# A change to a kernel

A Trainium2 kernel in raw Bass. Each change is traced through the code before it is run; then its result is given, and at the end why.

## The inputs

From the reference program:

~~~python
D_MODEL = 1024
BATCH = 1
SEQ = 256
DEPTH = 2
DEC_BATCH = 8
DEC_SEQ = 1
PAST_LEN = 1024
PAGE_SIZE = 128
N_MIXERS = 2
N_SSM_LAYERS = (DEPTH + 1) // 2
N_ATTN_LAYERS = DEPTH // 2
EPS = 1e-6
SSM_EXPAND = 2
SSM_D_INNER = SSM_EXPAND * D_MODEL
SSM_HEAD_DIM = 64
SSM_HEADS = SSM_D_INNER // SSM_HEAD_DIM
SSM_GROUPS = 4
SSM_HEADS_PER_GROUP = SSM_HEADS // SSM_GROUPS
SSM_D_STATE = 128
CONV_WIDTH = 4
SSD_CHUNK = 128
SSM_CONV_DIM = SSM_D_INNER + 2 * SSM_GROUPS * SSM_D_STATE
SSM_IN_DIM = SSM_D_INNER + SSM_CONV_DIM + SSM_HEADS
DT_MIN = 0.001
DT_MAX = 0.1
ATTN_PATTERNS = ((128, 1), (512, 4), (2048, 16))
N_ATTN_GROUPS = len(ATTN_PATTERNS)
ATTN_HEAD_DIM = 64
ATTN_HEADS = D_MODEL // ATTN_HEAD_DIM
ATTN_WIDTH = ATTN_HEADS * ATTN_HEAD_DIM
ATTN_BLOCK = 128
ATTN_SCALE = ATTN_HEAD_DIM ** -0.5
N_EXPERT_GROUPS = 4
EXPERTS_PER_GROUP = 8
TOP_K_INNER = 2
D_EXPERT = 512
kernel_name = 'hybrid_ssd_dilated_swa_hmoe_step'
~~~

The reference program's inputs, by name, type and shape:

~~~text
x_prompt: float32 [1, 256, 1024]
x_sample: float32 [8, 1, 1024]
state_conv: float32 [1, 8, 3, 3072]
state_ssm: float32 [1, 8, 32, 64, 128]
cache_kv_w128: float32 [1, 8, 128, 2, 16, 64]
cache_kv_w512: float32 [1, 8, 512, 2, 16, 64]
cache_kv_w2048: float32 [1, 8, 1024, 2, 16, 64]
norm_mix: float32 [2, 1024]
norm_ffn: float32 [2, 1024]
norm_final: float32 [1024]
ssm_in_proj: float32 [1, 1024, 5152]
ssm_conv_w: float32 [1, 4, 3072]
ssm_conv_b: float32 [1, 3072]
ssm_dt_bias: float32 [1, 32]
ssm_a_log: float32 [1, 32]
ssm_d: float32 [1, 32]
ssm_norm: float32 [1, 2048]
ssm_out_proj: float32 [1, 2048, 1024]
attn_qkv: float32 [1, 1024, 9216]
attn_out: float32 [1, 1024, 1024]
moe_route_group: float32 [2, 1024, 4]
moe_route_expert: float32 [2, 4, 1024, 8]
moe_w_gate_up: float32 [2, 4, 8, 1024, 1024]
moe_w_down: float32 [2, 4, 8, 512, 1024]
~~~

## The kernel

This version passes the check below. Parts that the changes do not touch are left out, as marked.

~~~python
from contextlib import ExitStack
import concourse.bass as bass
from concourse import mybir
ALU = mybir.AluOpType
ACT = mybir.ActivationFunctionType
F32 = mybir.dt.float32
I32 = mybir.dt.int32
AX = mybir.AxisListType.X
P = 128
D = 1024
DT = D // P
TP = 256
NS = 8
T = TP + NS
ROWS = (P, P, NS)
EPS = 1e-6
DI = 2 * D
HD = 64
SH = DI // HD
SG = 4
N = 128
CD = DI + 2 * SG * N
CW = 4
CT = CD // P
XT_TILES = DI // P
TPG = XT_TILES // SG
IN_DIM = DI + CD + SH
PADW = CW - 1
SAMP0 = PADW + TP
# ... lines 30 to 35 stand in the diff
NGRP = len(PATTERNS)
KEYS = [min(w, PAST) // dil for w, dil in PATTERNS]
SCALE = HD ** -0.5
NEG = -1.0e30
EG = 4
# ... lines 41 to 43 left out
SLOTS = 64
# ... lines 45 to 54 left out
def bass_hybrid_step(nc, a, outs):
    (y_p, y_s, conv_p, conv_s, ssm_p, ssm_s, kv0_p, kv0_s, kv1_p, kv1_s, kv2_p, kv2_s) = outs
    kv_p = (kv0_p, kv1_p, kv2_p)
    kv_s = (kv0_s, kv1_s, kv2_s)
    caches = (a["cache_kv_w128"], a["cache_kv_w512"], a["cache_kv_w2048"])
    with ExitStack() as ctx:
        ctx.enter_context(nc.allow_non_contiguous_dma("short per-head vectors"))
        def sb(name, shape, dt=F32):
            return ctx.enter_context(nc.sbuf_tensor(name, shape, dt))
        def sem(name):
            return ctx.enter_context(nc.semaphore(name))
        ring = sb("ring", [P, RING, CH])
        X = sb("X", [P, 3, D])
        hT = sb("hT", [P, DT, T])
        ident = sb("ident", [P, P])
        upper = sb("upper", [P, P])
        strict = sb("strict", [P, P])
        ones = sb("ones", [P, P])
# ... lines 73 to 84 left out
        bank = [ctx.enter_context(nc.psum_tensor(f"bank{i}", [P, 512], F32)) for i in range(8)]
        class Area:
            def __init__(self, at=0):
                self.at = at
            def __call__(self, *shape):
                n = 1
                for s in shape:
                    n *= s
                v = arena[:, self.at:self.at + n]
                self.at += n
                assert self.at <= ARENA, self.at
                if len(shape) == 2:
                    return v.rearrange("p (a b) -> p a b", b=shape[1])
                if len(shape) == 3:
                    return v.rearrange("p (a b c) -> p a b c", b=shape[1], c=shape[2])
                if len(shape) == 4:
                    return v.rearrange("p (a b c d) -> p a b c d", b=shape[1], c=shape[2], d=shape[3])
                return v
# ... lines 103 to 109 left out
        conv_out = m(CT, T)
# ... lines 111 to 114 left out
        dA_tok = m(3, SH)
        cs_tok = m(2, SH)
        w_tok = m(2, SH)
        b_tok = m(2, SG * N)
        d_col = m(16)
        head_v = m(8)
        d_row = m(16)
        dAe = m(XT_TILES, NS)
        ysum = m(T)
        after_vec = m.at
# ... lines 125 to 132 left out
        xdt = m(2, TPG * P)
        xw = m(2, TPG * P)
        seg = m(2, 512)
        cbm = m(3, P)
# ... lines 137 to 149 stand in the diff
        cwrow = m(P)
        m = Area(0)
        xn_m = m(3, D)
        csr = m(CD)
# ... lines 154 to 175 left out
        gfin = m(D)
# ... lines 177 to 179 left out
        yT = qT
        V_in = Area(m.at)(2, NGRP, D)
# ... lines 182 to 187 left out
        mask = m(NGRP, 3 * P)
# ... lines 189 to 192 left out
        prod = m(NGRP, DT * NS)
        vTs = m(NGRP, DT * NS)
        O_st = m(5, 2, AH)
        M_, Mn, L_, al, rs = (O_st[:, i, :, :] for i in range(5))
# ... lines 197 to 202 stand in the diff
        y_s1 = K_in.rearrange("p a n -> p (a n)")[:, 1152:1344].rearrange("p (g c) -> p g c", g=NGRP)
        y_s2 = K_in.rearrange("p a n -> p (a n)")[:, 1344:1408]
        same = K_in.rearrange("p a n -> p (a n)")[:, 1408:1536]
        loads = [[sem(f"weights{l}_landed{i}") for i in range(RING)] for l in range(2)]
# ... lines 207 to 213 stand in the diff
        s_achain = sem("scalar_step")
# ... lines 215 to 222 left out
        n_xn = sem("norm_rows")
# ... lines 224 to 241 left out
        s_tkv = sem("scan_tokens_ready")
# ... lines 243 to 246 left out
        s_csb = sem("cs_broadcast")
        s_seg = sem("segments")
        s_dec = sem("decays")
        s_M = sem("scores_ready")
        s_yp = sem("scan_products")
        s_E = sem("offset_decay")
        s_y = sem("scan_rows")
        s_Sp = sem("state_products")
        s_S1 = sem("state_copied")
        s_So = sem("state_ready")
        s_Sst = [sem(f"state_stored{i}") for i in range(2)]
        s_dtk = sem("decode_rows_pe")
        s_dcv = sem("decode_rows_ready")
# ... lines 260 to 268 stand in the diff
        s_zs = sem("z_silu")
# ... lines 270 to 275 left out
        s_ot = sem("out_transposed")
# ... lines 277 to 280 left out
        m_ex = sem("router_exps")
# ... lines 282 to 288 stand in the diff
                self.cm = sem(f"shares_built{l}")
# ... lines 290 to 310 left out
        kvst = sem("kv_stored")
        h_s = sem("head_scores")
        h_m = sem("head_masked")
# ... lines 314 to 318 left out
        h_o = sem("head_output")
# ... lines 320 to 323 left out
        c_p = sem("sample_softmax_pe")
        c_v = sem("sample_softmax_vector")
# ... lines 326 to 340 stand in the diff
        def _(sp):
            def chunk_used(n):
                if n < 6:
# ... lines 344 to 349 stand in the diff
                dn = a["moe_w_down"][l].rearrange("g e (k p) n -> (g e) p k n", p=P)
                def chunk(j, pair, e):
                    slot = (MOE_SLOT[l] + j) % RING
                    half = slice((j // 2) * DE, (j // 2 + 1) * DE)
                    if j < 4:
                        sp.wait_ge(s.gu, pair * 2 + (j // 2 + 1))
                        src = gu[bass.ds(e + j % 2, 1), :, :, half]
                    else:
                        sp.wait_ge(s.dn, pair * 2 + (j - 3))
                        src = dn[bass.ds(e + (j - 4), 1)]
# ... lines 360 to 365 stand in the diff
                with sp.Fori(0, rounds) as r:
                    with sp.Fori(1, PAIRS) as q:
                        for j in range(6):
                            chunk(j, r * PAIRS + q, q * 2)
                    with sp.If(r + 1 < rounds):
                        for j in range(6):
# ... lines 372 to 379 stand in the diff
                    c = in_cols[n]
                    src = w_in[:, :, c:c + 512]
                    dst = ring[:, n % RING, :].rearrange("p (k n) -> p k n", k=DT)
                else:
                    c = (n - 10) * 256
# ... lines 385 to 390 stand in the diff
            for n in range(ATT_CHUNKS):
                slot = (STREAM_SLOT[1] + n) % RING
                if n < RING:
                    free = moes[0].gu if n < 4 else moes[0].dn
                    sp.wait_ge(free, rounds * NE + 1 + (n // 2 if n < 4 else n - 4))
                else:
                    sp.wait_ge(q_p, 4 * (n - RING + 1))
                if n < ATT_CHUNKS - 2:
                    g, j = n // 6, n % 6
                    c = (3 * g + 2 - j // 2) * D + (j % 2) * 512
                    src = qkv[:, :, c:c + 512]
                else:
                    c = (n - ATT_CHUNKS + 2) * 512
# ... lines 404 to 410 stand in the diff
        @block.gpsimd
        def _(pool):
            steps = [0]
            def link(ins):
                steps[0] += 1
                ins.then_inc(s_pchain, 1)
                pool.wait_ge(s_pchain, steps[0])
            def router_weights(l):
                pool.wait_ge(s_xa, 12 * l + 6)
                pool.dma_start(wr[:, :, 0:EG],
                               a["moe_route_group"][l].rearrange("(k p) g -> p k g", p=P)).then_inc(m_wr, 16)
# ... lines 422 to 438 stand in the diff
            pool.affine_select(out=ident[:, :], in_=ones[:, :], compare_op=ALU.is_equal, fill=0.0, base=0,
                               pattern=[[-1, P]], channel_multiplier=1).then_inc(s_const, 1)
            pool.affine_select(out=upper[:, :], in_=ones[:, :], compare_op=ALU.is_ge, fill=0.0, base=0,
                               pattern=[[1, P]], channel_multiplier=-1).then_inc(s_const, 1)
            pool.affine_select(out=strict[:, :], in_=ones[:, :], compare_op=ALU.is_gt, fill=0.0, base=0,
                               pattern=[[1, P]], channel_multiplier=-1).then_inc(s_const, 1)
            link(pool.affine_select(out=half[:, :], in_=ones[0:2, :], compare_op=ALU.is_ge, fill=0.0, base=0,
                                    pattern=[[1, P]], channel_multiplier=-HD))
            pool.affine_select(out=half[:, :], in_=half[:, :], compare_op=ALU.is_ge, fill=0.0, base=HD - 1,
                               pattern=[[-1, P]], channel_multiplier=HD).then_inc(s_const, 1)
            pool.iota(slot_no[:, :], [[1, SLOTS]], base=0, channel_multiplier=0,
                      allow_small_or_imprecise_dtypes=True).then_inc(s_const, 1)
# ... lines 451 to 456 left out
            for i, ct in enumerate(tile_order):
# ... lines 458 to 465 left out
                pool.tensor_copy(newc[:, ct, 0:PADW], raws[:, i % RAWS, TP:TP + PADW]).then_inc(s_nc, 1)
# ... lines 467 to 471 left out
            for t in range(XT_TILES):
                pool.wait_ge(s_So, t + 1)
                pool.dma_start(ssm_p[0, 0, 2 * t:2 * t + 2].rearrange("h p n -> (h p) n"),
# ... lines 475 to 499 stand in the diff
                link(pool.memset(mask[:, g, :], 0.0))
                for c0, c1, base in ((0, P, 0), (P, 3 * P, P)):
                    v_ = mask[:, g, c0:c1]
                    link(pool.affine_select(out=v_, in_=v_, compare_op=ALU.is_ge, fill=NEG, base=base,
                                            pattern=[[-1, c1 - c0]], channel_multiplier=1))
                    if g == 0:
                        link(pool.affine_select(out=v_, in_=v_, compare_op=ALU.is_ge, fill=NEG, base=P - base,
# ... lines 507 to 515 stand in the diff
                    n = KEYS[g]
                    if u >= 2:
                        pool.wait_ge(k_r, u - 1)
                    pool.dma_start(K_in[0:n, u % 2, :], cache_rows(g, b, 0)).then_inc(k_l[u % 2], 16)
            for g in range(NGRP):
# ... lines 521 to 524 left out
                pool.dma_start(kv_p[g][0, 0].rearrange("(c p) w h d -> p c (w h d)", p=P),
                               KV[:, lo:2, :, :].rearrange("p c w d -> p c (w d)")).then_inc(kvst, 16)
# ... lines 527 to 542 stand in the diff
                return pe.transpose(out, in_, ident[0:in_.shape[0], 0:in_.shape[0]])
            def norm(k, xn):
                pe.wait_ge(n_xn, 3 * (k + 1))
# ... lines 546 to 551 left out
            def moe(l):
# ... lines 553 to 640 left out
                for t, r in enumerate(ROWS):
                    for q in range(2):
                        j = 2 * t + q
                        if j >= 2:
# ... lines 645 to 658 stand in the diff
                    ct = 12 * q + c
                    mm = transpose(bank[5 + q][:, c * w:(c + 1) * w], csr[0:w, ct * P:(ct + 1) * P])
# ... lines 661 to 688 left out
            pe.wait_ge(s_tkv, 4)
# ... lines 690 to 696 left out
            for c in range(2):
# ... lines 698 to 703 stand in the diff
                    pe.wait_ge(s_So, TPG * g)
                for c in range(2):
                    for j in range(TPG):
                        mm = transpose(bank[6 + c][:, j * P:(j + 1) * P], conv_out[:, TPG * g + j, c * P:(c + 1) * P])
                    mm.then_inc(s_xtp, 1)
                pe.wait_ge(s_xdt, 2 * g + 2)
                Bg, Cg = conv_out[:, 16 + g, :], conv_out[:, 20 + g, :]
                for j, (cj, ci) in enumerate(((0, 0), (1, 1), (0, 1))):
                    mm = pe.matmul(bank[6][:, j * P:(j + 1) * P], Bg[:, cj * P:(cj + 1) * P], Cg[:, ci * P:(ci + 1) * P],
                                   start=True, stop=True)
# ... lines 714 to 729 stand in the diff
                    else:
                        pe.wait_ge(s_y, t - 1)
                    for h in range(2):
                        pe.matmul(yb[h * HD:(h + 1) * HD, 3 * P:4 * P],
# ... lines 734 to 944 left out
            mm.then_inc(c_p, 1)
            pe.wait_ge(c_v, 6 + NGRP)
            at = 0
            for g in range(NGRP):
                transpose(bank[6][0:KEYS[g], g * P:(g + 1) * P], p_s[:, at:at + KEYS[g]])
                mm = pe.matmul(bank[2][:, g * DT * NS:(g + 1) * DT * NS], PHp[:, g, :], fold[:, :],
                               start=True, stop=True)
                at += KEYS[g]
# ... lines 953 to 968 stand in the diff
# ... lines 969 to 989 left out
        def _(act):
# ... lines 991 to 999 left out
            def moe(l):
# ... lines 1001 to 1008 left out
                with act.Fori(0, rounds * PAIRS) as it:
# ... lines 1010 to 1016 left out
                    act.activation(CmT[:, :], bank[1][:, 0:T], ACT.Copy).then_inc(s.cpt, 1)
# ... lines 1018 to 1020 left out
# ... lines 1021 to 1029 stand in the diff
            act.wait_ge(s_dte, 1)
            act.activation(spt[0:SH, 2, :], spt[0:SH, 1, :], ACT.Exp, scale=-1.0).then_inc(s_dtz, 1)
            for i in range(CT + 2):
                if i < CT:
# ... lines 1034 to 1040 left out
                    act.activation(raws[:, i % RAWS, PADW:PADW + TP], b[:, 0:TP], ACT.Copy).then_inc(s_raw, 1)
# ... lines 1042 to 1055 left out
                act.activation(newr[0:11, q % 2, :], bank[5 + q % 2][0:11, :], ACT.Copy).then_inc(s_nrw, 1)
# ... lines 1057 to 1064 stand in the diff
                    act.wait_ge(s_y, t - 1)
                act.activation(Et[:, t % 2, :], bank[4 + t % 2][:, 3 * P:4 * P], ACT.Exp).then_inc(s_E, 1)
# ... lines 1067 to 1069 left out
                act.activation(hout[:, t % 2, :], bank[7][:, N:2 * N], ACT.Copy).then_inc(s_S1, 1)
            act.wait_ge(s_dtk, 2)
            act.activation(dAe[:, :, :], bank[4][:, 0:XT_TILES * NS].rearrange("p (t b) -> p t b", b=NS),
                           ACT.Exp).then_inc(s_dcv, 1)
# ... lines 1074 to 1196 left out
        def _(v):
            steps = [0]
            def link(ins):
                steps[0] += 1
                ins.then_inc(s_chain, 1)
                v.wait_ge(s_chain, steps[0])
# ... lines 1203 to 1227 left out
            def moe(l):
# ... lines 1229 to 1290 left out
                def slots(col):
                    for t in range(3):
                        ins = v.tensor_tensor(Pm[:, t, :, :], slot_no[:, :].unsqueeze(1).to_broadcast([P, 2, SLOTS]),
                                              bc(rk[:, t, col].unsqueeze(2), 2, SLOTS), ALU.is_equal)
                    ins.then_inc(s.peq, 1)
                def shares(col):
                    for t in range(3):
                        ins = v.tensor_tensor(Cm[:, t, :, :], Pm[:, t, :, :],
# ... lines 1299 to 1305 left out
                def add(n):
# ... lines 1307 to 1313 left out
                with v.Fori(0, rounds * PAIRS) as it:
# ... lines 1315 to 1321 left out
                    add(it)
                    tokens(it + 1)
                add(rounds * PAIRS)
                v.wait_ge(s.acc, rounds * (8 * PAIRS) + 9)
# ... lines 1326 to 1332 stand in the diff
            norm(0, xn_m, gmix(0))
# ... lines 1334 to 1355 left out
            for i, ct in enumerate(tile_order):
# ... lines 1357 to 1362 left out
                for w in range(1, CW):
                    c = cwcol[:, w * CT + ct:w * CT + ct + 1]
                    ins = v.scalar_tensor_tensor(out=acc, in0=r[:, w:w + CONV], scalar=c, in1=acc,
# ... lines 1366 to 1371 left out
            v.tensor_copy(dt_tok[:, 0:2, :], bt[:, 0, 0:2, :]).then_inc(s_tkv, 1)
            v.tensor_copy(dt_tok[0:NS, 2, :], bt[0:NS, 0, 2, :]).then_inc(s_tkv, 1)
            v.tensor_copy(dA_tok[:, 0:2, :], bt[:, 1, 0:2, :]).then_inc(s_tkv, 1)
            v.tensor_copy(dA_tok[0:NS, 2, :], bt[0:NS, 1, 2, :]).then_inc(s_tkv, 1)
# ... lines 1376 to 1378 left out
            v.tensor_tensor(w_tok[:, :, :], bt[:, :, 1, :], cs_tok[:, :, :], ALU.subtract).then_inc(s_tkv, 1)
            v.wait_ge(s_tk, 3)
            for c in range(2):
                v.tensor_copy(b_tok[:, c, :], bank[2 + c][:, :]).then_inc(s_tkv, 1)
            v.memset(ysum[:, 0:4], 0.0).then_inc(s_tkv, 1)
            v.wait_ge(s_achain, 1)
# ... lines 1385 to 1392 stand in the diff
                    v.wait_ge(s_xtp, 2 * g + c + 1)
                    xv = xdt[:, c, :].rearrange("p (h d) -> p h d", d=HD)
                    link(v.tensor_tensor(xv, bank[6 + c][:, :].rearrange("p (h d) -> p h d", d=HD),
                                         dt_tok[:, c, hs].unsqueeze(2).to_broadcast([P, 2 * TPG, HD]), ALU.mult))
# ... lines 1397 to 1400 left out
                for j in range(2):
                    v.tensor_tensor(cbm[:, j, :], bank[6][:, j * P:(j + 1) * P], upper[:, :], ALU.mult).then_inc(s_cbm, 1)
# ... lines 1403 to 1431 stand in the diff
            v.wait_ge(s_dcv, 3)
            eye8 = ident[0:NS, 0:NS].unsqueeze(2).to_broadcast([NS, NS, N])
            def rows_to_diagonal(j, g):
                r = sb_rows[0:NS, j * 512 + g * N:j * 512 + (g + 1) * N].unsqueeze(1).to_broadcast([NS, NS, N])
                v.tensor_tensor(diagm[0:NS, :, :], r, eye8, ALU.mult).then_inc(s_cbp, 1)
            for t in range(XT_TILES):
                g = t // TPG
                if t % TPG == 0:
                    if g >= 1:
                        v.wait_ge(s_op, 2 * t)
# ... lines 1442 to 1448 left out
                    for q in range(2):
# ... lines 1450 to 1468 stand in the diff
            for t in range(XT_TILES):
                v.tensor_tensor(conv_out[:, t, :], conv_out[:, t, :], zT[:, t, :], ALU.mult).then_inc(s_g, 1)
# ... lines 1471 to 1473 left out
            v.tensor_scalar(ss[:, 0:3], ss[:, 0:3], 1.0 / DI, EPS, ALU.mult, ALU.add).then_inc(s_gs, 1)
            v.wait_ge(s_gq, 2)
            link(v.reciprocal(rstd[:, 0:3], rstd[:, 0:3]))
            for t, r in enumerate(ROWS):
                for q in range(2):
                    v.wait_ge(s_ot, 2 * t + q + 1)
# ... lines 1480 to 1561 left out
            for c in range(2):
                o = O[:, c, :].rearrange("p (h d) -> p h d", d=HD)
                v.tensor_tensor(o, o, bc(L_[:, c, :].unsqueeze(2), AH, HD), ALU.mult).then_inc(o_n, 1)
            v.wait_ge(c_p, 1)
            v.wait_ge(k_r, NS * NGRP)
            v.tensor_copy(same[:, :], bank[7][:, 0:P]).then_inc(c_v, 1)
            n_keys = sum(KEYS) + NGRP
            v.wait_ge(c_p, 2)
            link(v.tensor_reduce(s_st[:, 0:1], bank[7][:, 0:n_keys], AX, ALU.max))
            v.tensor_scalar(s_st[:, 1:2], s_st[:, 0:1], -SCALE, None, ALU.mult).then_inc(c_v, 1)
            v.wait_ge(c_a, 1)
            link(v.reciprocal(s_st[:, 3:4], s_st[:, 2:3]))
            v.tensor_scalar(p_s[:, 0:n_keys], p_s[:, 0:n_keys], s_st[:, 3:4], None, ALU.mult).then_inc(c_v, 1)
            v.wait_ge(c_v, NGRP + 3)
# ... lines 1576 to 1596 stand in the diff
            moe(1)
            v.wait_ge(n_ss, 15)
# ... lines 1599 to 1608 stand in the diff
       "moe_w_gate_up", "moe_w_down"]
OUTS = [(1, TP, D), (NS, 1, D), (1, 1, PADW, CD), (1, NS, PADW, CD), (1, 1, SH, HD, N), (1, NS, SH, HD, N),
        (1, 1, 128, 2, AH, HD), (1, NS, 1, 2, AH, HD), (1, 1, TP, 2, AH, HD), (1, NS, 1, 2, AH, HD),
# ... lines 1612 to 1626 left out
~~~

## The check

Each version is built for the chip and then run in the instruction-level simulator with its race detector on. The run must end, and the outputs must be finite and agree with the reference within bounds. A version can fail by a data race, a semaphore race, a deadlock, NaN or inf, wrong values, a read of memory that it has not written, or a refusal by the build. The simulator fills memory that was never written with NaN and refuses most reads of bytes that still belong to an earlier tile.

## Change 1, to the kernel above

~~~diff
--- before.py
+++ after.py
@@ -30,6 +30,7 @@
 RAW = SAMP0 + CW * NS
 CONV = RAW - PADW
 RAWS = 8
+STATES = 3
 AH = 16
 PATTERNS = ((128, 1), (512, 4), (2048, 16))
 PAST = 1024
@@ -137,13 +138,13 @@
         Et = m(2, P)
         y1 = m(2, P)
         hout = m(2, P)
+        st_in = m(STATES, NS, N)
+        st_y = m(NS, N)
+        dtx = m(TPG * P)
+        m = Area(after_vec)
         sb_rows = m(2 * SG * N)
         diagm = m(NS, N)
         Cb = m(NS, N)
-        st_in = m(2, 4, N)
-        st_y = m(4, N)
-        dtx = m(TPG * P)
-        eyes = m(NS)
         m = Area(conv_end)
         dtw = m(DT, SH)
         vrow = m(P)
@@ -197,6 +198,9 @@
         xn_a = Area(2 * DT * T)(3, D)
         fold = sb("fold", [P, DT * NS])
         s_st = sb("s_st", [P, 8])
+        quarter = sb("quarter", [P, 4])
+        own_head = mask.rearrange("p g k -> p (g k)")[:, 0:512]
+        y_own = mask.rearrange("p g k -> p (g k)")[:, 512:1024]
         p_s = K_in.rearrange("p a n -> p (a n)")[:, 0:384]
         pTs = K_in.rearrange("p a n -> p (a n)")[:, 384:768].rearrange("p (g c) -> p g c", g=NGRP)
         PHp = K_in.rearrange("p a n -> p (a n)")[:, 768:1152].rearrange("p (g c) -> p g c", g=NGRP)
@@ -207,7 +211,6 @@
         s_ld = loads[0]
         s_xld = sem("x_landed")
         s_vld = sem("vectors_landed")
-        s_csld = sem("conv_state_landed")
         s_dtld = sem("dt_weights_landed")
         s_const = sem("constants_made")
         s_chain = sem("vector_step")
@@ -260,9 +263,9 @@
         s_cbp = sem("decode_c_pe")
         s_cbv = sem("decode_c_ready")
         s_op = sem("decode_outer")
-        s_stl = [sem(f"decode_state_landed{i}") for i in range(2)]
+        s_stl = [sem(f"decode_state_landed{i}") for i in range(STATES)]
         s_h = sem("decode_state_new")
-        s_hst = [sem(f"decode_state_stored{i}") for i in range(2)]
+        s_hst = [sem(f"decode_state_stored{i}") for i in range(STATES)]
         s_ys = sem("decode_rows_summed")
         s_zp = sem("z_projected")
         s_zc = sem("z_copied")
@@ -282,7 +285,6 @@
         m_mk = sem("token_masks")
         m_rk = sem("token_ranks")
         m_R = sem("rounds_known")
-        m_t = sem("experts_transposed")
         class Moe:
             def __init__(self, l):
                 self.peq = sem(f"slots_built{l}")
@@ -326,15 +328,18 @@
         c_a = sem("sample_softmax_scalar")
         v_l = [sem(f"cache_values_landed{i}") for i in range(2)]
         v_p = sem("cache_values_summed")
+        y_o = sem("own_channels_masked")
         o_n = sem("rows_divided")
         o_t = sem("rows_transposed")
         o_c = sem("rows_copied")
-        s_fin = sem("final_rows")
         block = ctx.enter_context(nc.Block())
         w_in = a["ssm_in_proj"][0].rearrange("(k p) n -> p k n", p=P)
         w_out = a["ssm_out_proj"][0].rearrange("(k p) n -> p k n", p=P)
         in_cols = [2 * DI, 2 * DI + 512] + [DI + 512 * i for i in range(4)] + [512 * i for i in range(4)]
         tile_order = [16 + i for i in range(8)] + list(range(16))
+        def cache_rows(g, b, kv):
+            w, dil = PATTERNS[g]
+            return caches[g][0, b, :, kv].rearrange("(n s) h d -> s n (h d)", s=dil)[0]
         def wait_chunk(eng, n):
             eng.wait_ge(s_ld[n % RING], 16 * (n // RING + 1))
         @block.sync
@@ -344,6 +349,14 @@
                     sp.wait_ge(s_prj, 4 * (n + 1))
                 else:
                     sp.wait_ge(s_zp, 4 * (n - 5))
+            def values_in():
+                sp.wait_ge(h_o, DT * NGRP)
+                sp.wait_ge(kvst, 32 * NGRP)
+                for b in range(NS):
+                    if b >= 2:
+                        sp.wait_ge(v_p, b - 1)
+                    for g in range(NGRP):
+                        sp.dma_start(V_in[0:KEYS[g], b % 2, g, :], cache_rows(g, b, 1)).then_inc(v_l[b % 2], 16)
             def moe_stream(l):
                 s = moes[l]
                 gu = a["moe_w_gate_up"][l].rearrange("g e (k p) n -> (g e) p k n", p=P)
@@ -360,6 +373,8 @@
                     dst = ring[:, slot, :].rearrange("p (k n) -> p k n", n=src.shape[3])
                     sp.dma_start(dst, src.rearrange("o p k n -> (o p) k n")).then_inc(loads[l][slot], 16)
                 for j in range(6):
+                    if l == 1 and j == 4:
+                        values_in()
                     chunk(j, 0, 0)
                 sp.wait_ge(m_R, l + 1)
                 rounds = sp.value_load(rounds_i[0:1, 0:1], min_val=1, max_val=ROUNDS)
@@ -372,8 +387,23 @@
                             chunk(j, r * PAIRS + PAIRS, 0)
                     sp.nop()
                 return rounds
+            sp.dma_start(X[:, 0:2, :], a["x_prompt"][0].rearrange("(t p) d -> p t d", p=P)).then_inc(s_xld, 16)
+            sp.dma_start(X[0:NS, 2, :], a["x_sample"].rearrange("b s d -> (b s) d")).then_inc(s_xld, 16)
             sp.dma_start(dtw[:, :, :], w_in[:, :, IN_DIM - SH:IN_DIM]).then_inc(s_dtld, 16)
+            def states_in(t):
+                if t == 0:
+                    sp.wait_ge(s_y, 1)
+                if t >= STATES:
+                    sp.wait_ge(s_hst[t % STATES], 16 * (t // STATES))
+                    sp.wait_ge(s_ys, t - STATES + 1)
+                sp.dma_start(st_in[:, t % STATES, :, :], a["state_ssm"][0, :, 2 * t:2 * t + 2].rearrange(
+                    "b h p n -> (h p) b n")).then_inc(s_stl[t % STATES], 16)
             for n in range(SSM_CHUNKS):
+                if n >= 12:
+                    for t in (range(0, 5) if n == 12 else range(5, 9)):
+                        states_in(t)
+                if n == 0:
+                    sp.wait_ge(s_xld, 32)
                 if n >= RING:
                     chunk_used(n - RING)
                 if n < 10:
@@ -385,6 +415,8 @@
                     src = w_out[:, :, c:c + 256]
                     dst = ring[:, n % RING, :].rearrange("p (k n) -> p k n", k=16)
                 sp.dma_start(dst, src).then_inc(s_ld[n % RING], 16)
+            for t in range(9, XT_TILES):
+                states_in(t)
             rounds = moe_stream(0)
             qkv = a["attn_qkv"][0].rearrange("(k p) n -> p k n", p=P)
             wo = a["attn_out"][0].rearrange("(k p) n -> p k n", p=P)
@@ -404,7 +436,9 @@
                     src = wo[:, :, c:c + 512]
                 sp.dma_start(ring[:, slot, :].rearrange("p (k n) -> p k n", k=DT), src).then_inc(loads[1][slot], 16)
             moe_stream(1)
-            sp.wait_ge(s_fin, 3)
+            sp.dma_start(gfin[:, :], a["norm_final"].rearrange("(o d) -> o d", o=1).to_broadcast([P, D])
+                         ).then_inc(s_vld, 16)
+            sp.wait_ge(n_xn, 15)
             sp.dma_start(y_p[0].rearrange("(t p) d -> p t d", p=P), X[:, 0:2, :]).then_inc(s_out, 16)
             sp.dma_start(y_s.rearrange("b s d -> (b s) d"), X[0:NS, 2, :]).then_inc(s_out, 16)
             sp.wait_ge(s_out, 32)
@@ -422,17 +456,6 @@
                 for g in range(EG):
                     pool.dma_start(wr[:, :, EG + EPG * g:EG + EPG * (g + 1)],
                                    a["moe_route_expert"][l, g].rearrange("(k p) e -> p k e", p=P)).then_inc(m_wr, 16)
-            pool.dma_start(X[:, 0:2, :], a["x_prompt"][0].rearrange("(t p) d -> p t d", p=P)).then_inc(s_xld, 16)
-            pool.dma_start(X[0:NS, 2, :], a["x_sample"].rearrange("b s d -> (b s) d")).then_inc(s_xld, 16)
-            pool.dma_start(vrow[0:16, :], a["norm_mix"].rearrange("l (t p) -> (l t) p", p=P)).then_inc(s_vld, 16)
-            pool.dma_start(vrow[16:32, :], a["norm_ffn"].rearrange("l (t p) -> (l t) p", p=P)).then_inc(s_vld, 16)
-            pool.dma_start(vrow[32:48, :], a["ssm_norm"].rearrange("l (t p) -> (l t) p", p=P)).then_inc(s_vld, 16)
-            pool.dma_start(vrow[48:72, :], a["ssm_conv_b"].rearrange("l (t p) -> (l t) p", p=P)).then_inc(s_vld, 16)
-            pool.dma_start(cwrow[0:96, :], a["ssm_conv_w"].rearrange("l w (t p) -> (l w t) p", p=P)).then_inc(s_vld, 16)
-            pool.dma_start(head_v[0:SH, 0:1], a["ssm_dt_bias"].rearrange("l h -> h l")).then_inc(s_vld, 16)
-            pool.dma_start(head_v[0:SH, 1:2], a["ssm_a_log"].rearrange("l h -> h l")).then_inc(s_vld, 16)
-            pool.dma_start(d_row[0:2, :], a["ssm_d"].rearrange("l (t r) -> (l r) t", r=2)).then_inc(s_vld, 16)
-            pool.dma_start(csr[0:CW * NS - NS, :], a["state_conv"][0].rearrange("b w c -> (b w) c")).then_inc(s_csld, 16)
             pool.dma_start(conv_s[0, :, 0:2, :].rearrange("b w c -> b (w c)"),
                            a["state_conv"][0, :, 1:3, :].rearrange("b w c -> b (w c)")).then_inc(s_pout, 16)
             link(pool.memset(ones[:, :], 1.0))
@@ -475,25 +498,15 @@
                                hout[:, t % 2, :]).then_inc(s_Sst[t % 2], 16)
             for i in range(2):
                 pool.wait_ge(s_Sst[i], 16 * XT_TILES // 2)
-            def state(x, t, q):
-                return x[0, 4 * q:4 * q + 4, 2 * t:2 * t + 2].rearrange("b h p n -> (h p) b n")
-            for u in range(2 * XT_TILES + 1):
-                if u < 2 * XT_TILES:
-                    if u == 0:
-                        pool.wait_ge(s_y, XT_TILES)
-                    if u >= 2:
-                        pool.wait_ge(s_hst[u % 2], 16 * (u // 2))
-                        pool.wait_ge(s_ys, u - 1)
-                    pool.dma_start(st_in[:, u % 2, :, :],
-                                   state(a["state_ssm"], u // 2, u % 2)).then_inc(s_stl[u % 2], 16)
-                if u >= 1:
-                    v = u - 1
-                    pool.wait_ge(s_h, v + 1)
-                    pool.dma_start(state(ssm_s, v // 2, v % 2), st_in[:, v % 2, :, :]).then_inc(s_hst[v % 2], 16)
+            for t in range(XT_TILES):
+                pool.wait_ge(s_h, 2 * t + 2)
+                pool.dma_start(ssm_s[0, :, 2 * t:2 * t + 2].rearrange("b h p n -> (h p) b n"),
+                               st_in[:, t % STATES, :, :]).then_inc(s_hst[t % STATES], 16)
             pool.wait_ge(s_pout, 16)
             for i in range(2):
                 pool.wait_ge(s_nst[i], 16 * CT // 4)
-                pool.wait_ge(s_hst[i], 16 * XT_TILES)
+            for i in range(STATES):
+                pool.wait_ge(s_hst[i], 16 * len(range(i, XT_TILES, STATES)))
             router_weights(0)
             pool.wait_ge(s_xa, 12)
             for g in range(NGRP):
@@ -507,9 +520,6 @@
                                                 pattern=[[1, c1 - c0]], channel_multiplier=-1))
             pool.iota(pT[:, 0, 0, :, :].rearrange("p a b -> p (a b)").bitcast(I32), [[-1, 3 * P]], base=4 * P,
                       channel_multiplier=1).then_inc(s_const, 1)
-            def cache_rows(g, b, kv):
-                w, dil = PATTERNS[g]
-                return caches[g][0, b, :, kv].rearrange("(n s) h d -> s n (h d)", s=dil)[0]
             def keys_of(g):
                 for b in range(NS):
                     u = NS * g + b
@@ -527,16 +537,19 @@
                 pool.dma_start(kv_s[g][0].rearrange("b s w h d -> b (s w h d)"),
                                kv_s_rows[0:NS, :]).then_inc(kvst, 16)
             keys_of(NGRP - 1)
-            pool.wait_ge(h_o, DT * NGRP)
-            pool.wait_ge(kvst, 32 * NGRP)
-            for b in range(NS):
-                if b >= 2:
-                    pool.wait_ge(v_p, b - 1)
-                for g in range(NGRP):
-                    pool.dma_start(V_in[0:KEYS[g], b % 2, g, :], cache_rows(g, b, 1)).then_inc(v_l[b % 2], 16)
+            pool.wait_ge(h_m, 2 * DT * NGRP)
+            link(pool.memset(own_head, 0.0))
+            own = own_head.rearrange("p (t h d) -> p t h d", t=4, h=2)
+            for c in range(2):
+                for q in range(2):
+                    link(pool.affine_select(out=own, in_=own, compare_op=ALU.not_equal, fill=1.0,
+                                            base=-(64 * c + 32 * q + 4 * q), pattern=[[-1, 4], [-8, 2], [0, HD]],
+                                            channel_multiplier=1))
+            link(pool.affine_select(out=quarter[:, :], in_=ones[:, 0:4], compare_op=ALU.is_ge, fill=0.0, base=0,
+                                    pattern=[[-32, 4]], channel_multiplier=1))
+            pool.affine_select(out=quarter[:, :], in_=quarter[:, :], compare_op=ALU.is_ge, fill=0.0, base=31,
+                               pattern=[[32, 4]], channel_multiplier=-1).then_inc(s_const, 1)
             router_weights(1)
-            pool.dma_start(gfin[:, :], a["norm_final"].rearrange("(o d) -> o d", o=1).to_broadcast([P, D])
-                           ).then_inc(s_vld, 16)
         @block.tensor
         def _(pe):
             def transpose(out, in_):
@@ -645,14 +658,14 @@
                             pe.wait_ge(s_xa, 12 * l + 6 + j - 1)
                         for d in range(4):
                             mm = transpose(bank[j % 2][0:r, d * P:(d + 1) * P], accT[:, 4 * q + d, t * P:t * P + r])
-                        mm.then_inc(m_t, 1)
+                        mm.then_inc(s_ot, 1)
             pe.wait_ge(s_const, 8)
-            pe.wait_ge(s_vld, 128)
+            pe.wait_ge(s_vld, 144)
             transpose(bank[7][:, 0:72], vrow[0:72, :])
             transpose(bank[7][:, 72:168], cwrow[0:96, :])
             pe.matmul(bank[7][:, 168:184], half[:, :], d_row[0:2, :], start=True, stop=True).then_inc(s_pvec, 1)
             norm(0, xn_m)
-            pe.wait_ge(s_csld, 16)
+            pe.wait_ge(s_vld, 144)
             w = (CW - 1) * NS
             for q in range(2):
                 for c in range(12):
@@ -698,6 +711,18 @@
                 for g in range(SG):
                     mm = transpose(bank[2 + c][:, g * N:(g + 1) * N], conv_out[:, 16 + g, c * P:(c + 1) * P])
             mm.then_inc(s_tk, 1)
+            def cs_rows(t):
+                if t < 2:
+                    pe.wait_ge(s_tkv, 8)
+                else:
+                    pe.wait_ge(s_seg, 4 * (t - 1))
+                for c in range(2):
+                    for h in range(2):
+                        mm = pe.matmul(bank[2 + t % 2][:, (2 * c + h) * P:(2 * c + h + 1) * P],
+                                       dA_tok[:, c, 2 * t + h:2 * t + h + 1].to_broadcast([P, P]), upper[:, :],
+                                       start=True, stop=True)
+                mm.then_inc(s_csb, 1)
+            cs_rows(0)
             for g in range(SG):
                 if g >= 1:
                     pe.wait_ge(s_cbm, 3 * g)
@@ -714,16 +739,8 @@
                 mm.then_inc(s_cb, 1)
                 for j in range(TPG):
                     t = TPG * g + j
-                    if t == 0:
-                        pe.wait_ge(s_tkv, 8)
-                    if t >= 2:
-                        pe.wait_ge(s_seg, 4 * (t - 1))
-                    for c in range(2):
-                        for h in range(2):
-                            mm = pe.matmul(bank[2 + t % 2][:, (2 * c + h) * P:(2 * c + h + 1) * P],
-                                           dA_tok[:, c, 2 * t + h:2 * t + h + 1].to_broadcast([P, P]), upper[:, :],
-                                           start=True, stop=True)
-                    mm.then_inc(s_csb, 1)
+                    if t + 1 < XT_TILES:
+                        cs_rows(t + 1)
                     yb = bank[4 + t % 2]
                     if t < 2:
                         pe.wait_ge(s_tkv, 8)
@@ -953,16 +970,29 @@
             mm.then_inc(c_p, 1)
             pe.wait_ge(c_a, 3)
             pe.wait_ge(o_c, 4)
+            pe.wait_ge(c_v, 7 + NGRP)
+            def own_channels(i):
+                pe.wait_ge(y_o, i + 1)
+                for t in range(4):
+                    mm = pe.matmul(bank[3][:, 16 * i + 4 * t:16 * i + 4 * t + 4], y_own[:, t * P:(t + 1) * P],
+                                   quarter[:, :], start=True, stop=True)
+                mm.then_inc(c_p, 1)
             for b in range(NS):
                 pe.wait_ge(v_l[b % 2], 48 * (b // 2 + 1))
-                for t in range(DT):
-                    c = 2 * (b * DT + t)
-                    for g in range(NGRP):
-                        n = KEYS[g]
-                        mm = pe.matmul(bank[4][:, c:c + 2], V_in[0:n, b % 2, g, t * P:(t + 1) * P],
-                                       pTs[0:n, g, t * NS + b:P:DT * NS], start=(g == 0), stop=(g == NGRP - 1))
+                if b >= 4 and b % 2 == 0:
+                    pe.wait_ge(y_o, b // 2 - 1)
+                for g in range(NGRP):
+                    n = KEYS[g]
+                    for q in range(2):
+                        r = 64 * (b % 2) + 32 * q
+                        mm = pe.matmul(bank[4 + b // 2 % 2][r:r + 2 * DT, :], pTs[0:n, g, b:P:NS],
+                                       V_in[0:n, b % 2, g, 512 * q:512 * q + 512],
+                                       start=(g == 0), stop=(g == NGRP - 1))
                 mm.then_inc(v_p, 1)
-            pe.wait_ge(c_v, 8 + NGRP)
+                if b >= 3 and b % 2:
+                    own_channels(b // 2 - 1)
+            own_channels(3)
+            pe.wait_ge(c_v, 9 + NGRP)
             for d in range(DT):
                 n = ATT_CHUNKS - 2 + d // 4
                 slot = (STREAM_SLOT[1] + n) % RING
@@ -1021,9 +1051,18 @@
                     act.wait_ge(s.dn, it * 2 + 4)
                     act.activation(ysl[:, 4:8, :], bank[3][:, :].rearrange("p (d s) -> p d s", d=4),
                                    ACT.Copy).then_inc(s.y, 1)
+            act.dma_start(vrow[0:16, :], a["norm_mix"].rearrange("l (t p) -> (l t) p", p=P)).then_inc(s_vld, 16)
+            act.dma_start(vrow[16:32, :], a["norm_ffn"].rearrange("l (t p) -> (l t) p", p=P)).then_inc(s_vld, 16)
+            act.dma_start(vrow[32:48, :], a["ssm_norm"].rearrange("l (t p) -> (l t) p", p=P)).then_inc(s_vld, 16)
+            act.dma_start(vrow[48:72, :], a["ssm_conv_b"].rearrange("l (t p) -> (l t) p", p=P)).then_inc(s_vld, 16)
+            act.dma_start(cwrow[0:96, :], a["ssm_conv_w"].rearrange("l w (t p) -> (l w t) p", p=P)).then_inc(s_vld, 16)
+            act.dma_start(head_v[0:SH, 0:1], a["ssm_dt_bias"].rearrange("l h -> h l")).then_inc(s_vld, 16)
+            act.dma_start(head_v[0:SH, 1:2], a["ssm_a_log"].rearrange("l h -> h l")).then_inc(s_vld, 16)
+            act.dma_start(d_row[0:2, :], a["ssm_d"].rearrange("l (t r) -> (l r) t", r=2)).then_inc(s_vld, 16)
+            act.dma_start(csr[0:CW * NS - NS, :], a["state_conv"][0].rearrange("b w c -> (b w) c")).then_inc(s_vld, 16)
             act.wait_ge(s_vvec, 3)
             norm(0, xn_m)
-            act.wait_ge(s_vld, 128)
+            act.wait_ge(s_vld, 144)
             act.wait_ge(s_dtp, 1)
             act.activation(spt[0:SH, 0, :], bank[4][0:SH, 0:T], ACT.Identity, bias=head_v[0:SH, 0:1]).then_inc(s_dtz, 1)
             act.activation(head_v[0:SH, 2:3], head_v[0:SH, 1:2], ACT.Exp).then_inc(s_dtz, 1)
@@ -1057,8 +1096,10 @@
             act.wait_ge(s_tkv, 5)
             act.activation(w_tok[:, :, :], w_tok[:, :, :], ACT.Exp).then_inc(s_achain, 1)
             for t in range(XT_TILES):
-                act.wait_ge(s_seg, 4 * (t + 1))
-                act.activation(seg[:, t % 2, :], seg[:, t % 2, :], ACT.Exp).then_inc(s_dec, 1)
+                for u in ((0, 1) if t == 0 else (t + 1,)):
+                    if u < XT_TILES:
+                        act.wait_ge(s_seg, 4 * (u + 1))
+                        act.activation(seg[:, u % 2, :], seg[:, u % 2, :], ACT.Exp).then_inc(s_dec, 1)
                 act.wait_ge(s_yp, t + 1)
                 if t >= 2:
                     act.wait_ge(s_So, t - 1)
@@ -1326,7 +1367,7 @@
                 for t, r in enumerate(ROWS):
                     for q in range(2):
                         j = 2 * t + q
-                        v.wait_ge(m_t, 6 * l + j + 1)
+                        v.wait_ge(s_ot, 12 * l + 6 + j + 1)
                         xs = X[0:r, t, 512 * q:512 * q + 512]
                         v.tensor_tensor(xs, xs, bank[j % 2][0:r, :], ALU.add).then_inc(s_xa, 1)
             v.wait_ge(s_vvec, 6)
@@ -1385,8 +1426,30 @@
             v.wait_ge(s_tkv, 8)
             for i in range(2):
                 v.wait_ge(s_nst[i], 16 * CT // 4)
+            def segments(t):
+                v.wait_ge(s_csb, t + 1)
+                if t >= 2:
+                    v.wait_ge(s_yp, t - 1)
+                for c in range(2):
+                    for h in range(2):
+                        q = 2 * c + h
+                        v.tensor_scalar(seg[:, t % 2, q * P:(q + 1) * P], bank[2 + t % 2][:, q * P:(q + 1) * P],
+                                        cs_tok[:, c, 2 * t + h:2 * t + h + 1], 0.0,
+                                        ALU.subtract, ALU.min).then_inc(s_seg, 1)
+            def finish(t):
+                v.wait_ge(s_E, t + 1)
+                yb = bank[4 + t % 2]
+                v.tensor_tensor(y1[:, t % 2, :], yb[:, 2 * P:3 * P], Et[:, t % 2, :], ALU.mult)
+                link(v.scalar_tensor_tensor(out=conv_out[:, t, 0:TP], in0=conv_out[:, t, 0:TP],
+                                            scalar=d_col[:, t:t + 1], in1=yb[:, 0:TP], op0=ALU.mult, op1=ALU.add))
+                v.tensor_tensor(conv_out[:, t, P:TP], conv_out[:, t, P:TP], y1[:, t % 2, :], ALU.add).then_inc(s_y, 1)
+                v.wait_ge(s_S1, t + 1)
+                v.scalar_tensor_tensor(out=hout[:, t % 2, :], in0=bank[7][:, 0:N], scalar=Et[:, t % 2, P - 1:P],
+                                       in1=hout[:, t % 2, :], op0=ALU.mult, op1=ALU.add).then_inc(s_So, 1)
+            segments(0)
             for g in range(SG):
                 if g >= 1:
+                    finish(TPG * g - 1)
                     v.wait_ge(s_Sp, TPG * g)
                 hs = slice(2 * TPG * g, 2 * TPG * (g + 1))
                 for c in range(2):
@@ -1403,29 +1466,16 @@
                 v.tensor_copy(cbm[:, 2, :], bank[6][:, 2 * P:3 * P]).then_inc(s_cbm, 1)
                 for j in range(TPG):
                     t = TPG * g + j
-                    v.wait_ge(s_csb, t + 1)
-                    if t >= 2:
-                        v.wait_ge(s_yp, t - 1)
-                    for c in range(2):
-                        for h in range(2):
-                            q = 2 * c + h
-                            v.tensor_scalar(seg[:, t % 2, q * P:(q + 1) * P], bank[2 + t % 2][:, q * P:(q + 1) * P],
-                                            cs_tok[:, c, 2 * t + h:2 * t + h + 1], 0.0,
-                                            ALU.subtract, ALU.min).then_inc(s_seg, 1)
                     v.wait_ge(s_dec, t + 1)
                     v.wait_ge(s_cbm, 3 * g + 3)
                     sv = seg[:, t % 2, :].rearrange("p (c h i) -> p c h i", c=2, h=2)
                     v.tensor_tensor(sv, sv, cbm[:, 0:2, :].unsqueeze(2).to_broadcast([P, 2, 2, P]),
                                     ALU.mult).then_inc(s_M, 1)
-                    v.wait_ge(s_E, t + 1)
-                    yb = bank[4 + t % 2]
-                    link(v.tensor_tensor(y1[:, 0, :], yb[:, 2 * P:3 * P], Et[:, t % 2, :], ALU.mult))
-                    link(v.scalar_tensor_tensor(out=conv_out[:, t, 0:TP], in0=conv_out[:, t, 0:TP],
-                                                scalar=d_col[:, t:t + 1], in1=yb[:, 0:TP], op0=ALU.mult, op1=ALU.add))
-                    v.tensor_tensor(conv_out[:, t, P:TP], conv_out[:, t, P:TP], y1[:, 0, :], ALU.add).then_inc(s_y, 1)
-                    v.wait_ge(s_S1, t + 1)
-                    v.scalar_tensor_tensor(out=hout[:, t % 2, :], in0=bank[7][:, 0:N], scalar=Et[:, t % 2, P - 1:P],
-                                           in1=hout[:, t % 2, :], op0=ALU.mult, op1=ALU.add).then_inc(s_So, 1)
+                    if t + 1 < XT_TILES:
+                        segments(t + 1)
+                    if j >= 1:
+                        finish(t - 1)
+            finish(XT_TILES - 1)
             v.wait_ge(s_dtk, 1)
             for j in range(2):
                 v.tensor_copy(sb_rows[0:NS, j * 512:(j + 1) * 512], bank[2 + j][0:NS, :]).then_inc(s_dcv, 1)
@@ -1450,19 +1500,19 @@
                         link(v.tensor_copy(Cb[:, 4 * q:4 * q + 4, :],
                                            bank[6 + q][:, :].rearrange("p (b n) -> p b n", n=N)))
                     rows_to_diagonal(0, g)
+                st = st_in[:, t % STATES, :, :]
+                v.wait_ge(s_stl[t % STATES], 16 * (t // STATES + 1))
                 for q in range(2):
-                    u = 2 * t + q
-                    st = st_in[:, q, :, :]
-                    v.wait_ge(s_stl[q], 16 * (t + 1))
-                    link(v.tensor_tensor(st, st, dAe[:, t, 4 * q:4 * q + 4].unsqueeze(2).to_broadcast([P, 4, N]),
-                                         ALU.mult))
-                    v.wait_ge(s_op, u + 1)
-                    v.tensor_tensor(st, st, bank[6 + q][:, :].rearrange("p (b n) -> p b n", n=N),
-                                    ALU.add).then_inc(s_h, 1)
-                    v.wait_ge(s_h, u + 1)
-                    link(v.tensor_tensor(st_y[:, :, :], st, Cb[:, 4 * q:4 * q + 4, :], ALU.mult))
-                    v.tensor_reduce(ysum[:, 4 * q:4 * q + 4], st_y[:, :, :], AX, ALU.add).then_inc(s_ys, 1)
-                v.wait_ge(s_ys, 2 * t + 2)
+                    v.wait_ge(s_op, 2 * t + q + 1)
+                    for i in range(4):
+                        b = 4 * q + i
+                        ins = v.scalar_tensor_tensor(out=st[:, b, :], in0=st[:, b, :], scalar=dAe[:, t, b:b + 1],
+                                                     in1=bank[6 + q][:, i * N:(i + 1) * N], op0=ALU.mult, op1=ALU.add)
+                    ins.then_inc(s_h, 1)
+                v.wait_ge(s_h, 2 * t + 2)
+                link(v.tensor_tensor(st_y[:, :, :], st, Cb[:, :, :], ALU.mult))
+                v.tensor_reduce(ysum[:, 0:NS], st_y[:, :, :], AX, ALU.add).then_inc(s_ys, 1)
+                v.wait_ge(s_ys, t + 1)
                 link(v.scalar_tensor_tensor(out=conv_out[:, t, TP:T], in0=conv_out[:, t, TP:T], scalar=d_col[:, t:t + 1],
                                             in1=ysum[:, 0:NS], op0=ALU.mult, op1=ALU.add))
             v.wait_ge(s_zs, 1)
@@ -1576,21 +1626,30 @@
             for g in range(NGRP):
                 v.tensor_scalar(PHp[:, g, :], same[:, :], p_s[:, sum(KEYS) + g:sum(KEYS) + g + 1], None,
                                 ALU.mult).then_inc(c_v, 1)
+            v.wait_ge(o_c, 4)
+            v.memset(bank[4][:, :], 0.0)
+            v.memset(bank[5][:, :], 0.0).then_inc(c_v, 1)
             v.wait_ge(c_p, 3)
             v.wait_ge(q_vs, DT * NGRP)
             link(v.tensor_tensor(y_s1[:, :, :], bank[2][:, 0:NGRP * DT * NS].rearrange("p (g c) -> p g c", g=NGRP),
                                  vTs[:, :, :], ALU.mult))
             link(v.tensor_tensor(y_s2, y_s1[:, 0, :], y_s1[:, 1, :], ALU.add))
             link(v.tensor_tensor(y_s2, y_s2, y_s1[:, 2, :], ALU.add))
-            v.wait_ge(v_p, NS)
-            for h in range(2):
-                r = slice(h * HD, (h + 1) * HD)
-                got = bank[4][r, 0:2 * DT * NS].rearrange("p (b t h) -> p t b h", b=NS, h=2)[:, :, :, h]
-                v.tensor_tensor(yT[r, :, TP:T], got, y_s2[r, :].rearrange("p (t b) -> p t b", b=NS),
+            v.wait_ge(s_const, 10)
+            for i in range(NS // 2):
+                v.wait_ge(v_p, 2 * i + 2)
+                if i >= 1:
+                    v.wait_ge(c_p, 3 + i)
+                v.tensor_tensor(y_own, bank[4 + i % 2][:, :], own_head, ALU.mult).then_inc(y_o, 1)
+            v.wait_ge(c_p, 3 + NS // 2)
+            for q in range(2):
+                got = bank[3][:, 0:DT * NS].rearrange("p (i t c q) -> p t i c q", i=4, t=4, c=2)[:, :, :, :, q]
+                v.tensor_tensor(yT[:, 4 * q:4 * q + 4, TP:T].rearrange("p t (i c) -> p t i c", c=2), got,
+                                y_s2[:, 4 * q * NS:(4 * q + 4) * NS].rearrange("p (t i c) -> p t i c", i=4, c=2),
                                 ALU.add).then_inc(c_v, 1)
             for t, r in enumerate(ROWS):
                 for q in range(2):
-                    v.wait_ge(s_ot, 6 + 2 * t + q + 1)
+                    v.wait_ge(s_ot, 12 + 2 * t + q + 1)
                     xs = X[0:r, t, 512 * q:512 * q + 512]
                     v.tensor_tensor(xs, xs, bank[3 + q][0:r, :], ALU.add).then_inc(s_xa, 1)
             norm(3, xn_e, gffn(1))
@@ -1599,10 +1658,10 @@
             v.tensor_scalar(ss[:, 0:3], ss[:, 0:3], 1.0 / D, EPS, ALU.mult, ALU.add).then_inc(n_var, 1)
             v.wait_ge(n_std, 5)
             link(v.reciprocal(rstd[:, 0:3], rstd[:, 0:3]))
-            v.wait_ge(s_vld, 144)
+            v.wait_ge(s_vld, 160)
             for t, r in enumerate(ROWS):
                 v.scalar_tensor_tensor(out=X[0:r, t, :], in0=X[0:r, t, :], scalar=rstd[0:r, t:t + 1],
-                                       in1=gfin[0:r, :], op0=ALU.mult, op1=ALU.mult).then_inc(s_fin, 1)
+                                       in1=gfin[0:r, :], op0=ALU.mult, op1=ALU.mult).then_inc(n_xn, 1)
 INS = ["x_prompt", "x_sample", "state_conv", "state_ssm", "cache_kv_w128", "cache_kv_w512", "cache_kv_w2048",
        "norm_mix", "norm_ffn", "norm_final", "ssm_in_proj", "ssm_conv_w", "ssm_conv_b", "ssm_dt_bias", "ssm_a_log",
        "ssm_d", "ssm_norm", "ssm_out_proj", "attn_qkv", "attn_out", "moe_route_group", "moe_route_expert",
~~~

### Trace

1. The diff in order.
- Layout: `st_in` becomes `m(STATES, NS, N)`, `st_y` doubles, and `sb_rows`, `diagm`, `Cb` move to `Area(after_vec)`. `eyes` goes.
- New `quarter`, with `own_head` and `y_own` inside `mask`.
- Semaphores: `s_csld`, `m_t`, `s_fin` removed; `y_o` added; `s_stl` and `s_hst` have three entries.
- SP gains the X, state, V_in and `gfin` loads; ACT gains nine vector loads; Pool loses these and builds `own_head` and `quarter`.
- PE gets `cs_rows` one tile ahead and a new cached-value product in banks 4/5 with gather in bank 3.
- ACT runs segment exps one tile ahead.
- Vector gets `segments`/`finish`, fused decode state, the masked gather, and new `s_ot`, `s_vld`, `n_xn` counts.

2. Layout. From `after_vec`, assuming `xdt` starts there: `xdt` 1024, `xw` 1024, `seg` 1024, `cbm` 384, then `Et`, `y1`, `hout` 256 each, ending at 4224. The moved `sb_rows` + `diagm` + `Cb` is 3072, exactly over `xdt`, `xw`, `seg`. Do PE reads of those still run? Vector writes `sb_rows` after `finish(15)`, which waits `s_E` 16 and `s_S1` 16, both downstream of PE's last products. `st_in` occupies 4224..7296 and `dtx` ends at 8832, below the old 9352. Does the early state load at `s_y` 1 hit convolution buffers? Vector waits both `s_nst` totals before `segments(0)`, so stores, and the copies feeding them, precede `s_y` 1. Left-out lines hold the exact conv layout.

3. Vector loads. ACT issues 4 into `vrow`, 1 `cwrow`, 2 `head_v`, 1 `d_row`, 1 `csr`: nine, so 144. PE and ACT wait 144, the full total, so no partial count is used there. `gfin` makes 160, and Vector waits 160. X gives `s_xld` 32, as before.

4. `s_ot` merge. SSM output 1–6, moe(0) waits `12*0+6+j+1` = 7–12, attention 13–18 by `12 + 2*t + q + 1`, moe(1) 19–24. All come from PE in that order. `n_xn`: four norms give 12, final rows 13–15, SP waits 15.

5. Scan pipeline, first trips. PE: `cs_rows(0)` in bank 2 after `s_tkv` 8 (`b_tok` copies have left banks 2/3). At t=0 it issues `cs_rows(1)` in bank 3. Vector: `segments(0)`, M(0) after `s_dec` 1, `segments(1)`. ACT exps u=0, then u=1 after `s_seg` 8, then waits `s_yp` 1. Vector t=1: M(1), `segments(2)` waits `s_csb` 3 and `s_yp` 1, then `finish(0)`. PE at t=1 issued `cs_rows(2)` after `s_seg` 4, meaning bank 2's reader finished. No cycle.

6. Middle trip and group edge. t=3: M(3), `segments(4)`, `finish(2)`; ACT at t=3 needs `s_seg` 20, already supplied, and gives `s_E` 4; then g=1 opens with `finish(3)`, giving `s_So` 4, which PE's group start awaits. At t=4 ACT waits `s_seg` 24, from `segments(5)`, issued after M(4) and before `finish(4)`. PE's `s_y, t - 1` is `finish(t-2)`, done at Vector step t-1. Last: `cs_rows` and `segments` stop at 15, `finish(15)` follows the loop. PE's wait before overwriting bank 7 per tile is in left-out lines.

7. `finish`: does the third operation read `y1` unordered, since the first carries no link? The second is linked, and its increment fires after the earlier Vector operation in the strict FIFO. The Trainium skill's Vector page warns of back-to-back reads without a semaphore; here a waited operation stands between.

8. Decode states. `states_in(3)` waits `s_hst[0]` 16 and `s_ys` 1; `states_in(9)` waits `s_hst[0]` 48 and `s_ys` 7, so tile 6 is stored and consumed. Vector waits `s_stl` 16*(t//3+1). `s_h` stays two per tile; Pool waits 2t+2. Final store totals: 6, 5, 5 times 16. Could SP blocking before chunk 12 hang decode? Chunks 10 and up hold `w_out`, multiplied after Vector's gating by `zT`; decode needs none. `dAe[:, t, b:b+1]` is a legal per-partition scalar, and bank 6+q supplies the sole PSUM tensor.

9. V loads on SP before chunk 4 of moe(1). RING is six by the `n < 4`/`dn` split; chunks 0–3 reuse slots of qkv chunks, 4 and 5 those of the two `wo` chunks. `wo` needs `yT`, which needs V, and V precedes chunk 4. No cycle shown. `h_o` 24 and `kvst` 96 still guard.

10. Value product. Row 64c+32q+m takes `pTs` column 8m+b, where m = 8h+t. Mask equality gives p = 64c+36q+t'+8h, with t = 4q+t': the same row. `quarter` column j covers partitions 32j..32j+31, j=2c+q, landing at column 16i+4t'+2c+q; `got` unpacks (i t c q) and b=2i+c. Output starts 0/32/64/96 are legal column tiles, and 512 fp32 fill one bank.

11. Rows 16–31 of each quadrant: NaN? Vector zeroes banks 4/5 first. By the Trainium skill's PSUM page, a starting matmul clears bits, not data, and regions are per quadrant, so interleaved q groups do not clear each other.

12. Counts. `c_v`: the passing 6+NGRP includes PHp; memset makes 7+NGRP, the two adds 9+NGRP. `c_p`: own(i) gives 4+i; Vector waits 3+i before rewriting `y_own` and 7 at the end. PE b=4 waits `y_o` 1, b=6 `y_o` 2, each after Vector read that bank. own(2) at b=7 needs `v_p` 6 and `c_p` 5, both earlier; own(3) likewise. Bank 3 is reread by PE only after `c_v` 9+NGRP. `o_c` 4 guards the memsets.

13. `own_head` overlays `mask`; Pool waits `h_m` 48 = 16 heads × 3. `link` orders its fills, and the closing `quarter` increment is the tenth of `s_const` if the iota was ninth, in line with PE's earlier 8. `y_own` is written only after that.

14. Weighing: every traced count agrees. The riskiest access is PE's rewrite of banks 4/5 for b≥4 beside Vector's masked read, closed by `pe.wait_ge(y_o, b // 2 - 1)`. Residual doubt sits in bank 7 and conv-era overlays, whose lines are omitted. The forecast is a pass.

Verdict before the run: it passes the check (chance of passing: 79 in 100).

### Result

The version passed the check.

## Why change 1 passed

A near version failed with a semaphore race:

~~~text
SemaphoreRace: PE (I-793) waits for semaphore $113 vectors_landed >= 128, which can be met by Activation (I-4477) (incremented it to 16), Activation (I-4478) (incremented it to 32), Activation (I-4479) (incremented it to 48), Activation (I-4480) (incremented it to 64), Activation (I-4481) (incremented it to 80), Activation (I-4482) (incremented it to 96), Activation (I-4483) (incremented it to 112), Activation (I-4484) (incremented it to 128) and also by Activation (I-4478) (incremented it to 32), Activation (I-4479) (incremented it to 48), Activation (I-4480) (incremented it to 64), Activation (I-4481) (incremented it to 80), Activation (I-4482) (incremented it to 96), Activation (I-4483) ( [cut]
~~~

From that version to this one:

~~~diff
--- before.py
+++ after.py
@@ -661,5 +661,5 @@
                         mm.then_inc(s_ot, 1)
             pe.wait_ge(s_const, 8)
-            pe.wait_ge(s_vld, 128)
+            pe.wait_ge(s_vld, 144)
             transpose(bank[7][:, 0:72], vrow[0:72, :])
             transpose(bank[7][:, 72:168], cwrow[0:96, :])
@@ -1063,5 +1063,5 @@
             act.wait_ge(s_vvec, 3)
             norm(0, xn_m)
-            act.wait_ge(s_vld, 128)
+            act.wait_ge(s_vld, 144)
             act.wait_ge(s_dtp, 1)
             act.activation(spt[0:SH, 0, :], bank[4][0:SH, 0:T], ACT.Identity, bias=head_v[0:SH, 0:1]).then_inc(s_dtz, 1)
~~~

The change drops `s_csld` and puts the `csr` load on `s_vld`, so ACT now issues nine loads of 16 each there: 9 × 16 = 144. The places most easily broken are the two older waits, which were right at 128 when eight loads came on `s_vld` before `gfin` and `csr` had its own semaphore.

The near version differs only in having `pe.wait_ge(s_vld, 128)` and `act.wait_ge(s_vld, 128)`. Its message names the PE wait. The first set that meets 128 is I-4477 to I-4484; the second starts at I-4478, leaving I-4477 out, before the text is cut. The ninth increment is likely the `csr` load. With nine loads unordered in completion, 128 can be reached while one of them, perhaps a `vrow` part or `cwrow`, is still missing. The ACT wait has the same flaw, though the printed part does not name it.

The rule comes from the message: a wait must not be met by different sets of increments, where an increment it did not count is ordered neither after the wait nor after the increments it counted. The Trainium skill's DMA page agrees that completion is not FIFO per issuing engine, and that loads in flight on one semaphore can fill each other's count.

At 144 all nine are required. The tenth increment, `gfin`, comes from SP only after `moe_stream(1)`, and Vector waits for 160, again the full total.

The trace in hindsight. The forecast was right. Step 3 decided it: it counted nine loads to 144 and noted that both waits ask for the full total. Step 14 named a different riskiest access, the rewrite of banks 4/5.

A false phrase, in step 12: "Bank 3 is reread by PE". PE cannot read PSUM; it writes bank 3, and Vector reads it. The later write does stand behind `pe.wait_ge(c_v, 9 + NGRP)`, so the conclusion holds.

Steps 2 (start of `xdt`, convolution layout), 6 (bank 7), 9 (`RING`, slot numbers) and 13 (the ninth `s_const`) rested on left-out lines or a guess. The pass settles those doubts for the simulator check; a chip run is not run.

To carry over. When a load is moved onto a semaphore that other DMAs in flight share, recount the total and check that every wait needing any of those loads asks for all of them, older waits included.
